# A change to a kernel

A Trainium2 kernel in Tile. Each change is traced through the code before it is run; then its result is given, and at the end why.

## The inputs

From the reference program:

~~~python
D_MODEL = 2048
BATCH = 1
SEQ = 256
DEPTH = 1
N_MIXERS = 3
PLE_DIM = 256
NORM_EPS = 1e-6
NEG_INF = -1e30
TINY = 1e-30
Q_BLOCK = 128
N_BUCKETS = 32
BUCKET_MAX_DIST = 2048
N_BIAS_HEADS = 16
LRU_WIDTH = D_MODEL
LRU_BLOCKS = 8
LRU_BLOCK_W = LRU_WIDTH // LRU_BLOCKS
CONV_W = 4
LRU_C = 8.0
DIL_PATTERNS = ((128, 1), (512, 4), (2048, 16))
N_DIL = len(DIL_PATTERNS)
DIL_HEADS = 16
DIL_HEAD_DIM = 64
DIL_WIDTH = DIL_HEADS * DIL_HEAD_DIM
DIL_IN_COLS = N_DIL * 3 * DIL_WIDTH + DIL_WIDTH
NSA_HEADS = 16
NSA_KV_GROUPS = 4
NSA_REP = NSA_HEADS // NSA_KV_GROUPS
NSA_HEAD_DIM = 128
NSA_WIDTH = NSA_HEADS * NSA_HEAD_DIM
NSA_KV_WIDTH = NSA_KV_GROUPS * NSA_HEAD_DIM
CMP_BLOCK = 32
CMP_STRIDE = 16
CMP_HIDDEN = 512
SEL_BLOCK = 64
SEL_TOPK = 16
WIN = 512
SEL_QCHUNK = 16
FORCE_BONUS = 1e4
NSA_SPLITS = (NSA_WIDTH,) + (NSA_KV_WIDTH,) * 6 + (3 * NSA_HEADS, NSA_WIDTH)
NSA_IN_COLS = sum(NSA_SPLITS)
CTX_LEN = 256
GRID_W = 64
D_CONV = D_MODEL // 2
CONV_WIDTH = 31
def setup_inputs(seed=0):
    out = dict(first_inputs(seed))
    for name, value in second_inputs(seed + 1).items():
        if name != "x":
            out[name + "_2"] = value
    return out
def setup_inputs(seed=0):
    import zlib
    import numpy as np
    out = dict(_drawn_inputs(seed))
    spreads = {}
    factors = {'a_b_r': 23.717,
     'a_b_i': 8.0,
     'ctx_2': 8.0,
     'c_ctx_2': 8.0,
     'b_mod_2': 2.765,
     'norm_pre_mix_2': 4.624,
     'norm_post_mix_2': 6.061,
     'norm_pre_mlp_2': 5.13,
     'norm_post_mlp_2': 6.042,
     'conv_dw_b_2': 42.97,
     'conv_ln_g_2': 52.377,
     'conv_ln_b_2': 200.0,
     'hgrn_lb_logits_2': 8.0,
     'hgrn_norm_g_2': 7.763}
    for name, (base, spread) in spreads.items():
        noise = np.random.default_rng([zlib.crc32(name.encode()), seed]).standard_normal(out[name].shape)
        drawn = base * np.exp(spread * noise) if base else spread * noise
        out[name] = jnp.asarray(drawn.astype(out[name].dtype))
    for name, factor in factors.items():
        out[name] = (out[name] * factor).astype(out[name].dtype)
    return out
~~~

## The kernel

This version passes the check below.

~~~python
from contextlib import ExitStack
import numpy as np
import concourse.bass as bass
import concourse.tile as tile
from concourse import mybir
from concourse._compat import with_exitstack
F32 = mybir.dt.float32
F32R = mybir.dt.float32r
BF16 = mybir.dt.bfloat16
U8 = mybir.dt.uint8
AF = mybir.ActivationFunctionType
OP = mybir.AluOpType
P = 128
T = 256
KT = 16
EPS = 1e-6
SCRATCH = {"res_d": (P, KT, T), "pp_d": (P, KT, T), "sil_d": (2, 2048)}
PRM = {}
def _prm_layout():
    off = 0
    for name, n in (
        ("norm_pre", 16), ("norm_post", 16), ("conv_w", 64), ("conv_b", 16),
        ("b_r", 16), ("b_i", 16), ("lam", 16), ("b_mod", 96),
        ("pre_mix", 16), ("post_mix", 16), ("pre_mlp", 16), ("post_mlp", 16),
        ("dw_w", 31 * 8), ("dw_b", 8), ("ln_g", 8), ("ln_b", 8),
        ("lb", 32), ("hg", 8),
    ):
        PRM[name] = (off, off + n)
        off += n
    return off
NPRM = _prm_layout()
class Bg:
    def __init__(self):
        self.q = []
    def add(self, gen):
        self.q.append(gen)
        return gen
    def run(self, budget):
        while self.q and budget > 0:
            try:
                budget -= next(self.q[0])
            except StopIteration:
                self.q.pop(0)
    def finish(self, gen):
        while gen in self.q:
            try:
                next(self.q[0])
            except StopIteration:
                self.q.pop(0)
@with_exitstack
def mixer_pair_kernel(ctx: ExitStack, tc: tile.TileContext, a):
    nc = tc.nc
    act, tt, ts, stt = nc.scalar.activation, nc.vector.tensor_tensor, nc.vector.tensor_scalar, nc.vector.scalar_tensor_tensor
    def pool(name, **kw):
        return ctx.enter_context(tc.tile_pool(name=name, **kw))
    class Scope:
        def __init__(self, name, side="left"):
            self.cm = tc.tile_pool(name=name, bufs=1, side=side)
            self.pool = self.cm.__enter__()
        def close(self):
            self.cm.__exit__(None, None, None)
    consts = pool("consts", bufs=1)
    wts = pool("wts", bufs=1)
    big = pool("big", bufs=1)
    scr = pool("scr", bufs=1)
    psum = pool("psum", bufs=1, space=bass.MemoryType.PSUM)
    def bank(tag="mm", bufs=4):
        return psum.tile([P, 512], F32, name="ps_" + tag, tag=tag, bufs=bufs)
    def s256(bufs=4):
        return scr.tile([P, T], F32, name="s256", tag="s256", bufs=bufs)
    def s512(bufs=2):
        return scr.tile([P, 512], F32, name="s512", tag="s512", bufs=bufs)
    prm = consts.tile([P, NPRM], F32, name="prm")
    ident = consts.tile([P, P], F32, name="ident")
    ones = consts.tile([P, P], F32, name="ones")
    nc.vector.memset(ones, 1.0)
    zer = consts.tile([P, T], F32, name="zer")
    nc.vector.memset(zer, 0.0)
    epsc = consts.tile([P, 1], F32, name="epsc")
    nc.vector.memset(epsc, EPS)
    def col(name, i=0, n=1):
        o = PRM[name][0] + i
        return prm[:, o:o + n]
    def derived(name, n):
        return consts.tile([P, n], F32, name=name)
    def fetch(src, halves=2):
        w = wts.tile([P, 1024 * halves], F32, name="w", tag="w", bufs=3)
        nc.sync.dma_start(w, src)
        H, L = [], []
        for i in range(halves):
            h = wts.tile([P, 1024], F32R, name="wh", tag="wh", bufs=4)
            l = wts.tile([P, 1024], F32R, name="wl", tag="wl", bufs=4)
            ws = w[:, i * 1024:(i + 1) * 1024]
            act(h, ws, AF.Copy)
            tt(l, ws, h.bitcast(F32), op=OP.subtract)
            H.append(h)
            L.append(l)
        return H, L
    def mm(out, HL, xs, ktn=KT, koff=0, woff=0):
        H, L = HL
        xh, xl = xs
        for k in range(ktn):
            b = woff + k
            hh = H[b // 8][:, (b % 8) * P:(b % 8 + 1) * P]
            ll = L[b // 8][:, (b % 8) * P:(b % 8 + 1) * P]
            nc.tensor.matmul(out, hh, xh[:, koff + k, :], start=k == 0, stop=False)
            nc.tensor.matmul(out, hh, xl[:, koff + k, :], start=False, stop=False)
            nc.tensor.matmul(out, ll, xh[:, koff + k, :], start=False, stop=k == ktn - 1)
    def mm_group(srcs, outs, xs, prepare=None):
        def part(q):
            HL = []
            for i in range(2):
                w = wts.tile([P, 1024], F32, name="w", tag="w", bufs=3)
                for j in range(2):
                    nc.sync.dma_start(w[:, j * 512:(j + 1) * 512], srcs[2 * i + j][:, q * 512:(q + 1) * 512])
                h = wts.tile([P, 1024], F32R, name="wh", tag="wh", bufs=4)
                l = wts.tile([P, 1024], F32R, name="wl", tag="wl", bufs=4)
                act(h, w, AF.Copy)
                tt(l, w, h.bitcast(F32), op=OP.subtract)
                HL.append((h, l))
            return HL
        parts = [part(0), part(1)]
        for q in range(4):
            if prepare is not None:
                prepare(q)
            for k in range(4 * q, 4 * q + 4):
                for m in range(4):
                    h, l = parts[q][m // 2]
                    c = slice((m % 2) * 512 + (k % 4) * P, (m % 2) * 512 + (k % 4 + 1) * P)
                    n = xs[0].shape[2]
                    nc.tensor.matmul(outs[m][:, :n], h[:, c], xs[0][:, k, :], start=k == 0, stop=False)
                    nc.tensor.matmul(outs[m][:, :n], h[:, c], xs[1][:, k, :], start=False, stop=False)
                    nc.tensor.matmul(outs[m][:, :n], l[:, c], xs[0][:, k, :], start=False, stop=k == KT - 1)
            if q + 2 < 4:
                parts.append(part(q + 2))
    def group_banks():
        return [bank(), bank(), bank("sc", 2), bank("sc", 2)]
    def pair(tag, n=KT, w=T):
        return (big.tile([P, n, w], F32R, name=tag + "h", tag=tag + "h"),
                big.tile([P, n, w], F32R, name=tag + "l", tag=tag + "l"))
    def split(hl, k, src):
        act(hl[0][:, k, :], src, AF.Copy)
        tt(hl[1][:, k, :], src, hl[0][:, k, :].bitcast(F32), op=OP.subtract)
    def newton(r, sq, v):
        nc.vector.reciprocal(r, sq)
        tt(sq, r, r, op=OP.mult)
        tt(sq, sq, v, op=OP.mult)
        stt(r, sq, -3.0, r, op0=OP.add, op1=OP.mult)
    def rstd(sqs, n):
        ps = bank("aux", 2)
        for h in range(2):
            for i, s in enumerate(sqs):
                nc.tensor.matmul(ps[:, h:h + 1], s[:, h * P:(h + 1) * P], ones[:, 0:1],
                                 start=i == 0, stop=i == len(sqs) - 1)
        sm = scr.tile([P, 8], F32, name="n_c", tag="n_c", bufs=2)
        sq, v, r = sm[:, 0:2], sm[:, 2:4], sm[:, 4:6]
        act(sq, ps[:, 0:2], AF.Sqrt, scale=1.0 / n, bias=epsc)
        ts(v, ps[:, 0:2], 1.0 / n, EPS, op0=OP.mult, op1=OP.add)
        newton(r, sq, v)
        out = bank("aux", 2)
        for h in range(2):
            nc.tensor.matmul(out[:, h * P:(h + 1) * P], r[:, h:h + 1].to_broadcast([P, P]), ident, start=True, stop=True)
        return out[:, :T]
    def rstd_wide(sq_, n):
        ps = bank("aux", 2)
        nc.tensor.matmul(ps, ones, sq_, start=True, stop=True)
        sq = s512()
        v = scr.tile([P, 512], F32, name="n_v", tag="n_v", bufs=1)
        r = scr.tile([P, 512], F32, name="n_r", tag="n_r", bufs=1)
        act(sq, ps, AF.Sqrt, scale=1.0 / n, bias=epsc)
        ts(v, ps, 1.0 / n, EPS, op0=OP.mult, op1=OP.add)
        newton(r, sq, v)
        return r
    class SqAcc:
        def __init__(self):
            self.acc = scr.tile([P, T], F32, name="sqacc", tag="sqacc", bufs=2)
            self.n = 0
            self.last = None
        def add(self, src):
            if self.n == 0:
                act(self.acc, src, AF.Square)
            else:
                self.flush()
                self.last = s256()
                act(self.last, src, AF.Square)
            self.n += 1
        def flush(self):
            if self.last is not None:
                tt(self.acc, self.acc, self.last, op=OP.add)
                self.last = None
        def parts(self):
            self.flush()
            return [self.acc]
    bg = Bg()
    rsc = Scope("res")
    res = rsc.pool.tile([P, KT, T], F32, name="res")
    plp = Scope("ple0")
    pt = s512().rearrange("p (k t) -> p k t", k=2)
    nc.sync.dma_start(pt, a["p"])
    pth = plp.pool.tile([P, 2, T], F32R, name="pth")
    ptl = plp.pool.tile([P, 2, T], F32R, name="ptl")
    act(pth, pt, AF.Copy)
    tt(ptl, pt, pth.bitcast(F32), op=OP.subtract)
    pp = plp.pool.tile([P, KT, T], F32, name="pp")
    for u in range(2):
        HL = fetch(a["ple_w_proj"][u])
        if u == 0:
            for i in range(4):
                nc.sync.dma_start(res[:, 4 * i:4 * i + 4, :], a["x"][:, 4 * i:4 * i + 4, :])
            nc.sync.dma_start(prm, a["prm"])
            nc.sync.dma_start(ident, a["ident"])
        for m in range(8):
            ps = bank()
            mm(ps[:, :T], HL, (pth, ptl), ktn=2, woff=2 * m)
            act(pp[:, 8 * u + m, :], ps[:, :T], AF.Copy, scale=0.5)
    nc.sync.dma_start(a["pp_d"], pp)
    plp.close()
    gpre = derived("gpre", 16)
    ts(gpre, col("norm_pre", 0, 16), -0.5, None, op0=OP.mult)
    gpost = derived("gpost", 16)
    ts(gpost, col("norm_post", 0, 16), -0.5, None, op0=OP.mult)
    sq = SqAcc()
    for k in range(KT):
        sq.add(res[:, k, :])
    r2 = rstd(sq.parts(), 2048)
    U = pair("A")
    def u_tiles(q):
        for k in range(4 * q, 4 * q + 4):
            t = s256()
            stt(t, res[:, k, :], gpre[:, k:k + 1], r2, op0=OP.mult, op1=OP.mult)
            split(U, k, t)
    sp4 = derived("sp4", 16)
    sn4 = derived("sn4", 16)
    hbr = derived("hbr", 16)
    hbi = derived("hbi", 16)
    def lru_params():
        e = derived("sp_e", 16)
        s = derived("sp_s", 16)
        s2 = derived("sp_s2", 16)
        lam = col("lam", 0, 16)
        ts(s, lam, -1.0, None, op0=OP.mult)
        tt(e, s, lam, op=OP.min)
        act(e, e, AF.Exp)
        ts(sp4, s, 0.0, None, op0=OP.max)
        ts(s, e, 2.0, None, op0=OP.add)
        nc.vector.reciprocal(s2, s)
        tt(s, e, s2, op=OP.mult)
        tt(s2, s, s, op=OP.mult)
        ts(e, s2, 1.0 / 17, 1.0 / 15, op0=OP.mult, op1=OP.add)
        for d in (13, 11, 9, 7, 5, 3, 1):
            tt(e, e, s2, op=OP.mult)
            ts(e, e, 1.0 / d, None, op0=OP.add)
        tt(e, e, s, op=OP.mult)
        stt(sp4, e, 2.0, sp4, op0=OP.mult, op1=OP.add)
        ts(sp4, sp4, 4.0, None, op0=OP.mult)
        ts(sn4, sp4, -1.0, None, op0=OP.mult)
        ts(hbr, col("b_r", 0, 16), 0.5, None, op0=OP.mult)
        ts(hbi, col("b_i", 0, 16), 0.5, None, op0=OP.mult)
    lru_params()
    mod = derived("mod", 96)
    modc = derived("modc", 32)
    parts = derived("parts", 2 * 128)
    def silu_rows():
        t = scr.tile([16, 2, P], F32, name="sil", tag="sil")
        for i, n in enumerate(("c", "c_ctx")):
            nc.sync.dma_start(t[:, i, :], a[n].rearrange("(k p) -> k p", p=P))
        th = scr.tile([16, 2, P], F32, name="silt", tag="silt")
        act(th, t, AF.Tanh, scale=0.5)
        ts(th, th, 0.5, 0.5, op0=OP.mult, op1=OP.add)
        tt(t, t, th, op=OP.mult)
        for i in range(2):
            nc.sync.dma_start(a["sil_d"][i].rearrange("(k p) -> k p", p=P), t[:, i, :])
    def dots(js, jx, pl, bufs=2):
        for i in range(2):
            rows = {}
            for s_, jj in ((0, js), (1, jx)):
                if jj:
                    rows[s_] = pl.tile([P, 1024], F32, name="row", tag=f"row{s_}", bufs=1)
                    src = a["sil_d"][s_, i * 1024:(i + 1) * 1024]
                    nc.sync.dma_start(rows[s_], bass.AP(tensor=src.tensor, offset=src.offset, ap=[[0, P], [1, 1024]]))
            for j in sorted(set(js) | set(jx)):
                w = pl.tile([P, 1024], F32, name="wm", tag="wm", bufs=bufs)
                nc.sync.dma_start(w, a["w_mod"][j][:, i * 1024:(i + 1) * 1024])
                for s_, jj in ((0, js), (1, jx)):
                    if j in jj:
                        junk = pl.tile([P, 1024], BF16, name="junk", tag="junk", bufs=1)
                        o = i * 128 + s_ * 96 + j
                        stt(junk, w, 1.0, rows[s_], op0=OP.mult, op1=OP.mult, accum_out=parts[:, o:o + 1])
                        yield 1150
        for s_, jj, dst in ((0, js, mod), (1, jx, modc)):
            if jj:
                lo, n = jj[0], len(jj)
                o = s_ * 96 + lo
                tt(dst[:, lo:lo + n], parts[:, o:o + n], parts[:, 128 + o:128 + o + n], op=OP.add)
                tt(dst[:, lo:lo + n], dst[:, lo:lo + n], col("b_mod", lo, n), op=OP.add)
    silu_rows()
    ph = Scope("mod1", "right")
    mod_gen = bg.add(dots(range(32), range(16), ph.pool))
    lru = Scope("lru")
    Y = pair("B")
    XB, XC, AA, BT, HH = {}, {}, {}, {}, {}
    def xb_units(j, pss=None):
        xbp = lru.pool.tile([P, 2, T + 4], F32, name="xbp", tag="xbp", bufs=1)
        nc.vector.memset(xbp[:, :, 0:3], 0.0)
        for i in range(2):
            m = 2 * j + i
            if pss is None:
                HL = fetch(a["a_w_in"][m])
                ps = bank()
                mm(ps[:, :T], HL, U)
            else:
                ps = pss[i]
            act(xbp[:, i, 3:T + 3], ps[:, :T], AF.Copy)
            if pss is None:
                bg.run(2200)
        xc = lru.pool.tile([P, 2, T], F32, name="xc", tag="xc", bufs=2)
        xch = lru.pool.tile([P, 2, T], F32R, name="xch", tag="xch", bufs=2)
        xcl = lru.pool.tile([P, 2, T], F32R, name="xcl", tag="xcl", bufs=2)
        for i in range(2):
            m = 2 * j + i
            act(xc[:, i, :], xbp[:, i, 0:T], AF.Identity, scale=col("conv_w", m), bias=col("conv_b", m))
            for q in range(1, 4):
                stt(xc[:, i, :], xbp[:, i, q:q + T], col("conv_w", 16 * q + m), xc[:, i, :], op0=OP.mult, op1=OP.add)
        act(xch, xc, AF.Copy)
        tt(xcl, xc, xch.bitcast(F32), op=OP.subtract)
        XC[j] = (xc, xch, xcl)
    def ri_unit(j):
        xc, xch, xcl = XC.pop(j)
        HL = fetch(a["a_w_ri"][j], 1)
        th = lru.pool.tile([P, 2, 2, T], F32, name="th", tag="th", bufs=1)
        for g in range(2):
            for i in range(2):
                ps = bank()
                mm(ps[:, :T], HL, (xch, xcl), ktn=2, woff=g * 4 + i * 2)
                act(th[:, g, i, :], ps[:, :T], AF.Tanh, scale=0.5,
                    bias=(hbr if g == 0 else hbi)[:, 2 * j + i:2 * j + i + 1])
        aa = lru.pool.tile([P, 2, T], F32, name="aa", tag="aa", bufs=1)
        pw = lru.pool.tile([P, 2, T], F32, name="pw", tag="pw", bufs=2)
        for i in range(2):
            m = 2 * j + i
            act(aa[:, i, :], th[:, 0, i, :], AF.Exp, scale=sn4[:, m:m + 1], bias=sn4[:, m:m + 1])
            act(pw[:, i, :], th[:, 0, i, :], AF.Tanh, scale=sp4[:, m:m + 1], bias=sp4[:, m:m + 1])
        sqa = th[:, 0]
        act(sqa, aa, AF.Square)
        stt(pw, sqa, 1.0, pw, op0=OP.add, op1=OP.mult)
        act(pw, pw, AF.Sqrt, scale=0.25)
        bt = th[:, 1]
        stt(bt, bt, 1.0, xc, op0=OP.add, op1=OP.mult)
        tt(bt, bt, pw, op=OP.mult)
        hh = pw
        for i in range(2):
            nc.vector.tensor_tensor_scan(hh[:, i, :], aa[:, i, :], bt[:, i, :], 0.0, op0=OP.mult, op1=OP.add)
        HH[j] = hh
    def gate_units(j):
        hh = HH.pop(j)
        for i in range(2):
            m = 2 * j + i
            HL = fetch(a["a_w_in"][16 + m])
            ps = bank()
            mm(ps[:, :T], HL, U)
            th = s256()
            act(th, ps[:, :T], AF.Tanh, scale=0.5)
            stt(th, th, 1.0, ps[:, :T], op0=OP.add, op1=OP.mult)
            stt(th, th, 0.5, hh[:, i, :], op0=OP.mult, op1=OP.mult)
            split(Y, m, th)
            bg.run(2200)
    pss = group_banks()
    mm_group([a["a_w_in"][m] for m in range(4)], pss, U, u_tiles)
    xb_units(0, pss[0:2])
    xb_units(1, pss[2:4])
    for j in range(8):
        ri_unit(j)
        if j + 2 < 8:
            xb_units(j + 2)
        gate_units(j)
    lru.close()
    yph = Scope("y1")
    y = yph.pool.tile([P, KT, T], F32, name="y1")
    sq = SqAcc()
    for m in range(16):
        HL = fetch(a["a_w_out"][m])
        ps = bank()
        mm(ps[:, :T], HL, Y)
        act(y[:, m, :], ps[:, :T], AF.Copy, scale=gpost[:, m:m + 1])
        sq.add(ps[:, :T])
        bg.run(2600)
    r2 = rstd(sq.parts(), 2048)
    h1 = pair("A")
    def h1_tiles(q):
        for k in range(4 * q, 4 * q + 4, 2):
            yk, xk = y[:, k:k + 2, :], res[:, k:k + 2, :]
            tt(yk, yk, r2[:, None, :].to_broadcast([P, 2, T]), op=OP.mult)
            tt(xk, xk, yk, op=OP.add)
            act(h1[0][:, k:k + 2, :], xk, AF.Copy)
            tt(h1[1][:, k:k + 2, :], xk, h1[0][:, k:k + 2, :].bitcast(F32), op=OP.subtract)
    pss = group_banks()
    mm_group([a["ple_w_gate"][m] for m in range(4)], pss, h1, h1_tiles)
    yph.close()
    plp = Scope("ple")
    pp = plp.pool.tile([P, KT, T], F32, name="pp")
    nc.sync.dma_start(pp, a["pp_d"])
    sq = SqAcc()
    for m in range(16):
        if m < 4:
            ps = pss[m]
        else:
            HL = fetch(a["ple_w_gate"][m])
            ps = bank()
            mm(ps[:, :T], HL, h1)
        th = s256()
        act(th, ps[:, :T], AF.Tanh, scale=0.5)
        stt(th, th, 1.0, pp[:, m, :], op0=OP.add, op1=OP.mult)
        tt(res[:, m, :], res[:, m, :], th, op=OP.add)
        sq.add(res[:, m, :])
        if m >= 4:
            bg.run(2800)
    plp.close()
    bg.finish(mod_gen)
    hpre = derived("hpre", 16)
    ts(hpre, col("pre_mix", 0, 16), -0.5, None, op0=OP.mult)
    gm = derived("gm", 16)
    stt(gm, mod[:, 16:32], 1.0, hpre, op0=OP.add, op1=OP.mult)
    gc_ = derived("gc_", 16)
    ph.close()
    def modulated(dst, src, r, g, sh, ks):
        for k in ks:
            t = s256()
            stt(t, src[:, k, :], g[:, k:k + 1], r, op0=OP.mult, op1=OP.mult)
            act(dst[0][:, k, :], t, AF.Identity, bias=sh[:, k:k + 1])
            stt(dst[1][:, k, :], t, sh[:, k:k + 1], dst[0][:, k, :].bitcast(F32), op0=OP.add, op1=OP.subtract)
    r2 = rstd(sq.parts(), 2048)
    X = pair("A")
    pss = group_banks()
    mm_group([a["w_cvg"][m] for m in range(4)], pss, X,
             lambda q: modulated(X, res, r2, gm, mod[:, 0:16], range(4 * q, 4 * q + 4)))
    nc.sync.dma_start(a["res_d"], res)
    rsc.close()
    cx = Scope("ctx", "right")
    xc_t = cx.pool.tile([P, KT, T], F32, name="ctx")
    for i in range(2):
        nc.sync.dma_start(xc_t[:, 8 * i:8 * i + 8, :], a["ctx"][:, 8 * i:8 * i + 8, :])
    C = pair("B")
    def ctx_prep():
        yield from dots([], range(16, 32), cx.pool)
        stt(gc_, modc[:, 16:32], 1.0, hpre, op0=OP.add, op1=OP.mult)
        sq = SqAcc()
        for k in range(KT):
            sq.add(xc_t[:, k, :])
            yield 350
        r = rstd(sq.parts(), 2048)
        rc = cx.pool.tile([P, T], F32, name="rc")
        nc.vector.tensor_copy(rc, r)
        yield 3500
        for k in range(KT):
            modulated(C, xc_t, rc, gc_, modc[:, 0:16], [k])
            yield 700
    ctx_gen = bg.add(ctx_prep())
    hq = Scope("hq")
    CV = hq.pool.tile([P, 8, T], F32, name="CV")
    Q = hq.pool.tile([P, 8, T], F32, name="Q")
    def conv_task(t, src):
        o = CV[:, t, :]
        if t < 4:
            o4 = o.rearrange("p (r w) -> p r w", r=4)
            for j in range(31):
                if j == 0:
                    ts(o4, src[:, :, 0:64], col("dw_w", t), col("dw_b", t), op0=OP.mult, op1=OP.add)
                else:
                    stt(o4, src[:, :, j:j + 64], col("dw_w", 8 * j + t), o4, op0=OP.mult, op1=OP.add)
                yield 350
        else:
            ts(o, src, col("dw_w", 8 * 15 + t), col("dw_b", t), op0=OP.mult, op1=OP.add)
            yield 220
            for d in (1, 2, 3):
                n = T - 64 * d
                stt(o[:, 0:n], src[:, 64 * d:T], col("dw_w", 8 * (15 + d) + t), o[:, 0:n], op0=OP.mult, op1=OP.add)
                stt(o[:, 64 * d:T], src[:, 0:n], col("dw_w", 8 * (15 - d) + t), o[:, 64 * d:T], op0=OP.mult, op1=OP.add)
                yield 2 * n + 130
    def cv_units(t, pss=None):
        for i in range(2):
            if pss is None:
                HL = fetch(a["w_cvg"][2 * t + i])
                ps = bank()
                mm(ps[:, :T], HL, X)
            else:
                ps = pss[i]
            if i == 0:
                cv = s256()
                act(cv, ps[:, :T], AF.Copy, scale=0.5)
            else:
                th = s256()
                act(th, ps[:, :T], AF.Tanh, scale=0.5)
            if pss is None:
                bg.run(2600)
        if t < 4:
            u = hq.pool.tile([P, 4, 94], F32, name="up", tag="up", bufs=4)
            nc.vector.memset(u, 0.0)
            stt(u[:, :, 15:79], th.rearrange("p (r w) -> p r w", r=4), 1.0,
                cv.rearrange("p (r w) -> p r w", r=4), op0=OP.add, op1=OP.mult)
        else:
            u = hq.pool.tile([P, T], F32, name="uv", tag="uv", bufs=2)
            stt(u, th, 1.0, cv, op0=OP.add, op1=OP.mult)
        if t < 4:
            bg.add(conv_task(t, u))
        else:
            for _ in conv_task(t, u):
                pass
    lbt = derived("lbt", 16)
    lbe = derived("lbe", 16)
    c1 = derived("c1", 16)
    c2 = derived("c2", 16)
    c2n = derived("c2n", 16)
    l0, l1 = col("lb", 0, 16), col("lb", 16, 16)
    tt(lbt, l0, l1, op=OP.max)
    tt(c1, l0, lbt, op=OP.subtract)
    tt(c2, l1, lbt, op=OP.subtract)
    act(c1, c1, AF.Exp)
    act(c2, c2, AF.Exp)
    tt(c2, c1, c2, op=OP.add)
    nc.vector.reciprocal(lbe, c2)
    tt(lbt, c1, lbe, op=OP.mult)
    ts(c1, lbt, 0.5, 0.5, op0=OP.mult, op1=OP.add)
    ts(c2, lbt, -0.5, 0.5, op0=OP.mult, op1=OP.add)
    ts(c2n, c2, -1.0, None, op0=OP.mult)
    hng = derived("hng", 8)
    ts(hng, col("hg", 0, 8), -0.25, None, op0=OP.mult)
    masks = consts.tile([P, 7, P], U8, name="masks")
    for o, n in ((0, 4), (4, 3)):
        mk = s512()[:, :n * P].rearrange("p (l t) -> p l t", l=n)
        nc.sync.dma_start(mk, a["masks"][:, o:o + n, :])
        nc.vector.tensor_copy(masks[:, o:o + n, :], mk)
    def q_unit(h):
        HL = fetch(a["w_q"][h])
        ps = bank()
        mm(ps[:, :T], HL, X)
        th = s256()
        act(th, ps[:, :T], AF.Tanh, scale=0.5)
        q_ = s256()
        act(q_, ps[:, :T], AF.Copy, scale=0.5 * P ** -0.5)
        stt(Q[:, h, :], th, 1.0, q_, op0=OP.add, op1=OP.mult)
        bg.run(2600)
    def i_units(g):
        V = hpl.tile([P, 2, 512], F32, name="V", tag="V", bufs=1)
        VC = hpl.tile([P, 2, 512], F32, name="VC", tag="VC", bufs=1)
        acc = {}
        for u in range(4):
            H, L = fetch(a["w_i"][4 * g + u])
            for s, xs in ((0, X), (1, C)):
                for b in range(2):
                    if u == 0:
                        acc[s, b] = bank()
                    for k in range(4):
                        kk = 4 * u + k
                        hh = H[k // 2][:, (k % 2) * 512:(k % 2 + 1) * 512]
                        ll = L[k // 2][:, (k % 2) * 512:(k % 2 + 1) * 512]
                        xh = xs[0][:, kk, b * P:(b + 1) * P]
                        xl = xs[1][:, kk, b * P:(b + 1) * P]
                        nc.tensor.matmul(acc[s, b], xh, hh, start=kk == 0, stop=False)
                        nc.tensor.matmul(acc[s, b], xh, ll, start=False, stop=False)
                        nc.tensor.matmul(acc[s, b], xl, hh, start=False, stop=kk == 15)
            bg.run(7000)
        for s, dst in ((0, V), (1, VC)):
            for b in range(2):
                act(dst[:, b, :], acc[s, b], AF.Copy)
        return V, VC
    def half(x, arr, b, side):
        return x[:, arr].rearrange("p h t -> p (h t)").rearrange("p (n s b) -> p n s b", s=2, b=b)[:, :, side, :]
    def hgrn_task(hp, V, VC, ZY, FT, FC):
        q2 = Q[:, 2 * hp:2 * hp + 2, :]
        def vcol(v, b, h):
            o = ((2 * hp + h) % 4) * P
            return v[:, b, o:o + P]
        S0p = bank("aux", 2)
        for h in range(2):
            for d in range(2):
                pr = hpl.tile([P, T + 1], F32, name="pr", tag="pr", bufs=1)
                ks = hpl.tile([P, T], F32, name="ks", tag="ks", bufs=1)
                if d == 0:
                    nc.vector.memset(pr[:, T:T + 1], 1.0)
                    nc.vector.tensor_tensor_scan(pr[:, T - 1::-1], FC[:, 0, h, ::-1], zer, 1.0, op0=OP.mult, op1=OP.add)
                    stt(ks, FC[:, 0, h, :], 1.0, pr[:, 1:T + 1], op0=OP.subtract, op1=OP.mult)
                else:
                    nc.vector.memset(pr[:, 0:1], 1.0)
                    nc.vector.tensor_tensor_scan(pr[:, 1:T + 1], FC[:, 1, h, :], zer, 1.0, op0=OP.mult, op1=OP.add)
                    stt(ks, FC[:, 1, h, :], 1.0, pr[:, 0:T], op0=OP.subtract, op1=OP.mult)
                pt_ = bank("sc", 2)
                for b in range(2):
                    nc.tensor.transpose(pt_[:, b * P:(b + 1) * P], ks[:, b * P:(b + 1) * P], ident)
                kst = hpl.tile([P, T], F32, name="kst", tag="kst", bufs=1)
                act(kst, pt_[:, :T], AF.Copy)
                o_ = S0p[:, (2 * h + d) * P:(2 * h + d + 1) * P]
                for b in range(2):
                    nc.tensor.matmul(o_, kst[:, b * P:(b + 1) * P], vcol(VC, b, h), start=b == 0, stop=b == 1)
                yield 900
        S0 = hpl.tile([P, 512], F32, name="S0", tag="S0", bufs=1)
        act(S0, S0p, AF.Copy, scale=-1.0)
        tt(ZY[:, 0], q2, FT[:, 1], op=OP.mult)
        tt(ZY[:, 2], q2, FT[:, 0], op=OP.mult)
        yield 1200
        Kt = hpl.tile([P, 512], F32, name="Kt", tag="Kt", bufs=1)
        tt(Kt.rearrange("p (h t) -> p h t", h=2), ZY[:, 1], ZY[:, 3], op=OP.add)
        SC = hpl.tile([P, 2, 4, P], F32, name="SC", tag="SC", bufs=1)
        def scores(Kt, rhs):
            sp = bank("sc", 2)
            for h in range(2):
                for k in range(2):
                    o = h * T + k * P
                    nc.tensor.matmul(sp[:, o:o + P], Kt[:, o:o + P], rhs(h, k), start=True, stop=True)
            return sp
        sp = scores(Kt, lambda h, k: q2[:, h, k * P:(k + 1) * P])
        act(SC[:, :, 0:4:3, :], sp.rearrange("p (h k t) -> p h k t", h=2, k=2), AF.Copy)
        yield 700
        TT = FT
        z0 = ZY[:, 0, 0, 0:P]
        pd = list(list(z0.ap)[0])
        arr = 2 * T
        for lv in range(7):
            b = 1 << lv
            def diag(a0, off, n):
                return bass.AP(tensor=z0.tensor, offset=z0.offset + a0 * arr + off,
                               ap=[pd, [2 * b, n // (2 * b)], [2 * arr + b, 2], [1, b]])
            Kt = hpl.tile([P, 512], F32, name="Kt", tag="Kt", bufs=1)
            act(Kt.rearrange("p (n s j) -> p n s j", s=2, j=b), diag(1, 0, 512), AF.Copy)
            sp = scores(Kt, lambda h, k: diag(0, h * T + k * P, P))
            for h in range(2):
                nc.vector.copy_predicated(SC[:, h, 0:4:3, :], masks[:, lv, None, :].to_broadcast([P, 2, P]),
                                          sp[:, h * T:(h + 1) * T].rearrange("p (k t) -> p k t", k=2))
            yield 700
            n = 512 // (2 * b)
            def tot(d, side):
                v = TT[:, d].rearrange("p h n -> p (h n)").rearrange("p (n s) -> p n s", s=2)
                return v[:, :, side, None].to_broadcast([P, n, b])
            for arr_, side, d in ((2, 1, 0), (0, 0, 1), (1, 0, 0), (3, 1, 1)):
                z = half(ZY, arr_, b, side)
                tt(z, z, tot(d, 1 - side), op=OP.mult)
            T2 = hpl.tile([P, 2, 2, T // (2 * b)], F32, name=f"T{2 * b}", tag=f"T{2 * b}", bufs=1)
            v = TT.rearrange("p d h n -> p (d h n)").rearrange("p (n s) -> p n s", s=2)
            tt(T2.rearrange("p d h n -> p (d h n)"), v[:, :, 0], v[:, :, 1], op=OP.mult)
            TT = T2
            yield 1600
        sp = bank("sc", 2)
        for h in range(2):
            nc.tensor.matmul(sp[:, h * T:h * T + P], ZY[:, 1, h, 0:P], ZY[:, 2, h, P:T], start=True, stop=True)
            nc.tensor.matmul(sp[:, h * T + P:(h + 1) * T], ZY[:, 3, h, P:T], ZY[:, 0, h, 0:P], start=True, stop=True)
        act(SC[:, :, 1:3, :], sp.rearrange("p (h k t) -> p h k t", h=2, k=2), AF.Copy)
        for h in range(2):
            ts(ZY[:, 2, h, P:T], ZY[:, 2, h, P:T], TT[:, 0, h, 0:1], None, op0=OP.mult)
            ts(ZY[:, 0, h, 0:P], ZY[:, 0, h, 0:P], TT[:, 1, h, 1:2], None, op0=OP.mult)
        yield 700
        op_ = bank("aux", 2)
        for h in range(2):
            o = op_[:, h * T:(h + 1) * T]
            for b in range(2):
                nc.tensor.matmul(o, vcol(V, b, h), SC[:, h, 2 * b:2 * b + 2, :], start=b == 0, stop=False)
            nc.tensor.matmul(o, S0[:, 2 * h * P:(2 * h + 1) * P], ZY[:, 2, h, :], start=False, stop=False)
            nc.tensor.matmul(o, S0[:, (2 * h + 1) * P:(2 * h + 2) * P], ZY[:, 0, h, :], start=False, stop=True)
        sqo = s512()
        act(q2, op_.rearrange("p (h t) -> p h t", h=2), AF.Copy)
        act(sqo, op_, AF.Square)
        yield 300
        r = rstd_wide(sqo, P)
        yield 6000
        for h in range(2):
            hd = 2 * hp + h
            stt(Q[:, hd, :], Q[:, hd, :], hng[:, hd:hd + 1], r[:, h * T:(h + 1) * T], op0=OP.mult, op1=OP.mult)
        yield 1500
    def head_units(hp, V, VC):
        ZY = hpl.tile([P, 4, 2, T], F32, name="ZY", tag="ZY", bufs=1)
        FT = hpl.tile([P, 2, 2, T], F32, name="FT", tag="FT", bufs=1)
        FC = hpl.tile([P, 2, 2, T], F32, name="FC", tag="FC", bufs=1)
        for d in range(2):
            for h in range(2):
                hd = 2 * hp + h
                HL = fetch(a["w_ff" if d == 0 else "w_fb"][hd])
                ps = bank()
                mm(ps[:, :T], HL, X)
                mm(ps[:, T:], HL, C)
                th = s512()
                act(th, ps, AF.Tanh, scale=0.5)
                ci = 8 * d + hd
                a1, a2, a2n = c1[:, ci:ci + 1], c2[:, ci:ci + 1], c2n[:, ci:ci + 1]
                ts(FT[:, d, h, :], th[:, :T], a2, a1, op0=OP.mult, op1=OP.add)
                ts(ZY[:, 1 + 2 * d, h, :], th[:, :T], a2n, a2, op0=OP.mult, op1=OP.add)
                ts(FC[:, d, h, :], th[:, T:], a2, a1, op0=OP.mult, op1=OP.add)
                bg.run(7000)
        return bg.add(hgrn_task(hp, V, VC, ZY, FT, FC))
    cv_units(0, pss[0:2])
    cv_units(1, pss[2:4])
    for t in range(2, 8):
        cv_units(t)
    for h in range(8):
        q_unit(h)
    bg.finish(ctx_gen)
    cx.close()
    hgs = Scope("hg", "right")
    hpl = hgs.pool
    vv = i_units(0)
    g0 = head_units(0, *vv)
    g1 = head_units(1, *vv)
    bg.finish(g1)
    vv = i_units(1)
    g2 = head_units(2, *vv)
    g3 = head_units(3, *vv)
    lg = derived("lg", 8)
    lbh = derived("lbh", 8)
    ts(lg, col("ln_g", 0, 8), -0.25, None, op0=OP.mult)
    ts(lbh, col("ln_b", 0, 8), 0.5, None, op0=OP.mult)
    def ln_task():
        sm = s256()
        tt(sm, CV[:, 0, :], CV[:, 1, :], op=OP.add)
        for t in range(2, 8):
            tt(sm, sm, CV[:, t, :], op=OP.add)
        ps = bank("aux", 2)
        nc.tensor.matmul(ps[:, :T], ones, sm, start=True, stop=True)
        mu = s256()
        act(mu, ps[:, :T], AF.Copy, scale=1.0 / 1024)
        yield 2600
        sq = SqAcc()
        for t in range(8):
            tt(CV[:, t, :], CV[:, t, :], mu, op=OP.subtract)
            sq.add(CV[:, t, :])
        r2 = rstd(sq.parts(), 1024)
        yield 5000
        for t in range(8):
            z = s256()
            stt(z, CV[:, t, :], lg[:, t:t + 1], r2, op0=OP.mult, op1=OP.mult)
            th = s256()
            act(th, z, AF.Tanh, bias=lbh[:, t:t + 1])
            act(z, z, AF.Identity, bias=lbh[:, t:t + 1])
            stt(CV[:, t, :], th, 1.0, z, op0=OP.add, op1=OP.mult)
            yield 700
    def g_unit(h):
        HL = fetch(a["w_g"][h])
        ps = bank()
        mm(ps[:, :T], HL, X)
        th = s256()
        act(th, ps[:, :T], AF.Tanh, scale=0.5)
        stt(th, th, 1.0, ps[:, :T], op0=OP.add, op1=OP.mult)
        tt(Q[:, h, :], Q[:, h, :], th, op=OP.mult)
    ln_gen = bg.add(ln_task())
    for h in range(6):
        g_unit(h)
        bg.run(3500)
    bg.finish(ln_gen)
    g_unit(6)
    g_unit(7)
    hgs.close()
    mg = Scope("mg", "right")
    CS = (mg.pool.tile([P, 8, T], F32R, name="csh"), mg.pool.tile([P, 8, T], F32R, name="csl"))
    OH = (mg.pool.tile([P, 8, T], F32R, name="ozh"), mg.pool.tile([P, 8, T], F32R, name="ozl"))
    M = pair("B")
    TG = {}
    def gate_unit(m, w):
        HL = fetch(a[w][m])
        ps = bank()
        mm(ps[:, :T], HL, X)
        TG[w, m] = mg.pool.tile([P, T], F32, name="tg", tag="tg", bufs=6)
        act(TG[w, m], ps[:, :T], AF.Tanh, scale=0.5)
        bg.run(2600)
    def po_unit(m):
        HL = fetch(a["w_po"][m])
        yc = bank()
        mm(yc[:, :T], HL, CS, ktn=8)
        yh = bank()
        mm(yh[:, :T], HL, OH, ktn=8, woff=8)
        tg, th = TG.pop(("w_gc", m)), TG.pop(("w_gh", m))
        stt(tg, tg, 1.0, yc[:, :T], op0=OP.add, op1=OP.mult)
        stt(th, th, 1.0, yh[:, :T], op0=OP.add, op1=OP.mult)
        tt(tg, tg, th, op=OP.add)
        act(M[0][:, m, :], tg, AF.Copy, scale=0.5)
        stt(M[1][:, m, :], tg, 0.5, M[0][:, m, :].bitcast(F32), op0=OP.mult, op1=OP.subtract)
        bg.run(1300)
    gate_unit(0, "w_gc")
    gate_unit(0, "w_gh")
    for t in range(8):
        split(CS, t, CV[:, t, :])
    for t in range(8):
        split(OH, t, Q[:, t, :])
    hq.close()
    ph = Scope("mod2")
    mod_a = bg.add(dots(range(32, 48), [], ph.pool, 3))
    mod_b = bg.add(dots(range(48, 80), [], ph.pool, 3))
    for m in range(16):
        if m < 15:
            gate_unit(m + 1, "w_gc")
            gate_unit(m + 1, "w_gh")
        po_unit(m)
    mg.close()
    bg.finish(mod_a)
    gam = derived("gam", 16)
    stt(gam, col("post_mix", 0, 16), -0.5, mod[:, 32:48], op0=OP.mult, op1=OP.mult)
    yph = Scope("y2")
    y = yph.pool.tile([P, KT, T], F32, name="y2")
    rsc = Scope("res2", "right")
    res = rsc.pool.tile([P, KT, T], F32, name="res2")
    nc.sync.dma_start(res, a["res_d"])
    sq = SqAcc()
    for m in range(16):
        HL = fetch(a["w_out"][m])
        ps = bank()
        mm(ps[:, :T], HL, M)
        act(y[:, m, :], ps[:, :T], AF.Copy, scale=gam[:, m:m + 1])
        sq.add(ps[:, :T])
        bg.run(2600)
    bg.finish(mod_b)
    hml = derived("hml", 16)
    ts(hml, col("pre_mlp", 0, 16), -0.5, None, op0=OP.mult)
    gml = derived("gml", 16)
    stt(gml, mod[:, 64:80], 1.0, hml, op0=OP.add, op1=OP.mult)
    shf = mod[:, 48:64]
    H2 = pair("A", KT, T + 2)
    shb = shf[:, :, None].to_broadcast([P, KT, 2])
    act(H2[0][:, :, T:], shb, AF.Copy)
    tt(H2[1][:, :, T:], shb, H2[0][:, :, T:].bitcast(F32), op=OP.subtract)
    r2 = rstd(sq.parts(), 2048)
    sq = SqAcc()
    def h2_tiles(q):
        for k in range(4 * q, 4 * q + 4, 2):
            yk, xk = y[:, k:k + 2, :], res[:, k:k + 2, :]
            tt(yk, yk, r2[:, None, :].to_broadcast([P, 2, T]), op=OP.mult)
            tt(xk, xk, yk, op=OP.add)
            for j in (k, k + 1):
                act(H2[0][:, j, :T], res[:, j, :], AF.Copy, scale=gml[:, j:j + 1])
                stt(H2[1][:, j, :T], res[:, j, :], gml[:, j:j + 1], H2[0][:, j, :T].bitcast(F32),
                    op0=OP.mult, op1=OP.subtract)
                sq.add(res[:, j, :])
    pss = group_banks()
    mm_group([a["mlp_w1"][m] for m in range(4)], pss, H2, h2_tiles)
    r2p = rstd(sq.parts(), 2048)
    yph.close()
    ph.close()
    acp = Scope("acc")
    rr = acp.pool.tile([P, T], F32, name="rr")
    nc.vector.tensor_copy(rr, r2p)
    acc = acp.pool.tile([P, KT, T], F32, name="acc")
    mod_c = bg.add(dots(range(80, 96), [], acp.pool))
    sq = SqAcc()
    gaf = derived("gaf", 16)
    for c in range(4):
        Hd = pair("B")
        for m in range(16):
            if c == 0 and m < 4:
                ps = pss[m]
            else:
                HL = fetch(a["mlp_w1"][16 * c + m])
                ps = bank()
                mm(ps[:, :T + 2], HL, H2)
            sc1 = acp.pool.tile([P, 1], F32, name="sc1", tag="sc1", bufs=4)
            nc.vector.tensor_copy(sc1, ps[:, T:T + 1])
            t = s256()
            tt(t, ps[:, :T], rr, op=OP.mult)
            act(t, t, AF.Relu, bias=sc1)
            act(t, t, AF.Square)
            split(Hd, m, t)
            if not (c == 0 and m < 4):
                bg.run(1500)
        for m in range(16):
            HL = fetch(a["mlp_w2"][16 * c + m])
            ps = bank()
            mm(ps[:, :T], HL, Hd)
            if c == 0:
                act(acc[:, m, :], ps[:, :T], AF.Copy)
            else:
                tt(acc[:, m, :], acc[:, m, :], ps[:, :T], op=OP.add)
            if c == 3:
                sq.add(acc[:, m, :])
                act(acc[:, m, :], acc[:, m, :], AF.Copy, scale=gaf[:, m:m + 1])
            bg.run(1500)
        if c == 2:
            bg.finish(mod_c)
            stt(gaf, col("post_mlp", 0, 16), -0.5, mod[:, 80:96], op0=OP.mult, op1=OP.mult)
    r2 = rstd(sq.parts(), 2048)
    for k in range(0, KT, 4):
        yk, xk = acc[:, k:k + 4, :], res[:, k:k + 4, :]
        tt(yk, yk, r2[:, None, :].to_broadcast([P, 4, T]), op=OP.mult)
        tt(xk, xk, yk, op=OP.add)
        nc.sync.dma_start(a["out"][:, k:k + 4, :], xk)
    acp.close()
    rsc.close()
def _cols(v):
    return np.ascontiguousarray(np.asarray(v).reshape(-1, P).T)
def _act(x):
    x = np.asarray(x)
    n = x.shape[1] // P
    return np.ascontiguousarray(x.reshape(x.shape[0], n, P).transpose(2, 1, 0))
def _wt(w):
    k, m = w.shape
    return np.ascontiguousarray(w.reshape(k // P, P, m // P, P).transpose(2, 1, 0, 3)).reshape(m // P, P, k)
def _layout(i):
    g = {k: np.asarray(v) for k, v in i.items()}
    d = {}
    lb = g["hgrn_lb_logits_2"]
    prm = {
        "norm_pre": g["norm_pre"][0], "norm_post": g["norm_post"][0], "conv_w": g["a_conv_w"][0].reshape(-1),
        "conv_b": g["a_conv_b"][0], "b_r": g["a_b_r"][0].reshape(-1), "b_i": g["a_b_i"][0].reshape(-1),
        "lam": g["a_lam"][0], "b_mod": g["b_mod_2"][0], "pre_mix": g["norm_pre_mix_2"][0],
        "post_mix": g["norm_post_mix_2"][0], "pre_mlp": g["norm_pre_mlp_2"][0], "post_mlp": g["norm_post_mlp_2"][0],
        "dw_w": g["conv_dw_w_2"][0].reshape(-1), "dw_b": g["conv_dw_b_2"][0], "ln_g": g["conv_ln_g_2"][0],
        "ln_b": g["conv_ln_b_2"][0], "lb": lb.transpose(1, 0, 2).reshape(-1), "hg": g["hgrn_norm_g_2"][0],
    }
    d["prm"] = np.concatenate([_cols(prm[n]) for n in PRM], axis=1)
    d["x"] = _act(g["x"][0])
    d["ctx"] = _act(g["ctx_2"][0])
    d["p"] = _act(g["p"][0, 0])
    d["c"] = np.ascontiguousarray(g["c_2"][0])
    d["c_ctx"] = np.ascontiguousarray(g["c_ctx_2"])
    d["w_mod"] = np.ascontiguousarray(g["w_mod_2"][0].T).reshape(96, P, 2048)
    d["a_w_in"] = _wt(g["a_w_in"][0])
    ri = np.stack([g["a_w_r"][0], g["a_w_i"][0]], axis=1)
    d["a_w_ri"] = np.ascontiguousarray(ri.reshape(8, 2, 2, P, 2, P).transpose(0, 3, 1, 4, 2, 5)).reshape(8, P, 1024)
    d["a_w_out"] = _wt(g["a_w_out"][0])
    d["ple_w_proj"] = np.ascontiguousarray(
        _wt(g["ple_w_proj"][0]).reshape(2, 8, P, T).transpose(0, 2, 1, 3)).reshape(2, P, 2048)
    d["ple_w_gate"] = _wt(g["ple_w_gate"][0])
    w = g["w_in_2"][0]
    d["w_i"] = np.ascontiguousarray(
        w[:, :1024].reshape(4, 4, P, 2, 512).transpose(3, 0, 2, 1, 4)).reshape(8, P, 2048)
    for n, o, m in (("w_ff", 1024, 1024), ("w_fb", 2048, 1024), ("w_q", 3072, 1024), ("w_g", 4096, 1024),
                    ("w_gc", 7168, 2048), ("w_gh", 9216, 2048)):
        d[n] = _wt(w[:, o:o + m])
    d["w_cvg"] = np.stack([_wt(w[:, 5120:6144]), _wt(w[:, 6144:7168])], axis=1).reshape(16, P, 2048)
    d["w_po"] = np.concatenate([_wt(g["conv_pw_w_2"][0]), _wt(g["hgrn_out_w_2"][0])], axis=2)
    d["w_out"] = _wt(g["w_out_2"][0])
    d["mlp_w1"] = _wt(g["mlp_w1_2"][0])
    d["mlp_w2"] = np.concatenate([_wt(g["mlp_w2_2"][0][c * 2048:(c + 1) * 2048]) for c in range(4)], axis=0)
    d["ident"] = np.eye(P, dtype=np.float32)
    s = np.arange(P)
    xor = s[:, None] ^ s[None, :]
    d["masks"] = np.stack([((xor >> l) == 1) for l in range(7)], axis=1).astype(np.float32)
    return {k: np.ascontiguousarray(v) for k, v in d.items()}
def kernel(**inputs):
    import concourse.bacc as _bacc
    from concourse.bass_utils import run_bass_kernel_spmd as _run
    arrays = _layout(inputs)
    nc = _bacc.Bacc("TRN2", target_bir_lowering=False, num_devices=1)
    aps = {n: nc.dram_tensor("in_" + n, v.shape, mybir.dt.from_np(v.dtype), kind="ExternalInput").ap()
           for n, v in arrays.items()}
    aps["out"] = nc.dram_tensor("out", (P, KT, T), F32, kind="ExternalOutput").ap()
    for n, shape in SCRATCH.items():
        aps[n] = nc.dram_tensor(n, shape, F32, kind="Internal").ap()
    with tile.TileContext(nc) as tc:
        mixer_pair_kernel(tc, aps)
    r = _run(nc, [{"in_" + n: v for n, v in arrays.items()}], core_ids=[0])
    out = np.asarray(r.results[0]["out"])
    return np.ascontiguousarray(out.transpose(2, 1, 0)).reshape(1, T, 2048)
~~~

## The check

Each version is built for the chip and then run in the instruction-level simulator with its race detector on. The run must end, and the outputs must be finite and agree with the reference within bounds. A version can fail by a data race, a semaphore race, a deadlock, NaN or inf, wrong values, a read of memory that it has not written, or a refusal by the build. The simulator fills memory that was never written with NaN and refuses most reads of bytes that still belong to an earlier tile. Tile gives a tile its slot at its first write; tiles of one tag take their slots in the order in which the code first writes them, while other ready work may be reordered; a deadlock over slots is found when the kernel is built.

## Change 1, to the kernel above

~~~diff
--- before.py
+++ after.py
@@ -83,19 +83,21 @@
         return prm[:, o:o + n]
     def derived(name, n):
         return consts.tile([P, n], F32, name=name)
+    def fetch_half(src):
+        w = wts.tile([P, 1024], F32, name="w", tag="w", bufs=4)
+        if isinstance(src, list):
+            n = 1024 // len(src)
+            for j, s_ in enumerate(src):
+                nc.sync.dma_start(w[:, j * n:(j + 1) * n], s_)
+        else:
+            nc.sync.dma_start(w, src)
+        h = wts.tile([P, 1024], F32R, name="wh", tag="wh", bufs=4)
+        l = wts.tile([P, 1024], F32R, name="wl", tag="wl", bufs=4)
+        act(h, w, AF.Copy)
+        tt(l, w, h.bitcast(F32), op=OP.subtract)
+        return h, l
     def fetch(src, halves=2):
-        w = wts.tile([P, 1024 * halves], F32, name="w", tag="w", bufs=3)
-        nc.sync.dma_start(w, src)
-        H, L = [], []
-        for i in range(halves):
-            h = wts.tile([P, 1024], F32R, name="wh", tag="wh", bufs=4)
-            l = wts.tile([P, 1024], F32R, name="wl", tag="wl", bufs=4)
-            ws = w[:, i * 1024:(i + 1) * 1024]
-            act(h, ws, AF.Copy)
-            tt(l, ws, h.bitcast(F32), op=OP.subtract)
-            H.append(h)
-            L.append(l)
-        return H, L
+        return tuple(zip(*[fetch_half(src[:, i * 1024:(i + 1) * 1024]) for i in range(halves)]))
     def mm(out, HL, xs, ktn=KT, koff=0, woff=0):
         H, L = HL
         xh, xl = xs
@@ -108,17 +110,7 @@
             nc.tensor.matmul(out, ll, xh[:, koff + k, :], start=False, stop=k == ktn - 1)
     def mm_group(srcs, outs, xs, prepare=None):
         def part(q):
-            HL = []
-            for i in range(2):
-                w = wts.tile([P, 1024], F32, name="w", tag="w", bufs=3)
-                for j in range(2):
-                    nc.sync.dma_start(w[:, j * 512:(j + 1) * 512], srcs[2 * i + j][:, q * 512:(q + 1) * 512])
-                h = wts.tile([P, 1024], F32R, name="wh", tag="wh", bufs=4)
-                l = wts.tile([P, 1024], F32R, name="wl", tag="wl", bufs=4)
-                act(h, w, AF.Copy)
-                tt(l, w, h.bitcast(F32), op=OP.subtract)
-                HL.append((h, l))
-            return HL
+            return [fetch_half([srcs[2 * i + j][:, q * 512:(q + 1) * 512] for j in range(2)]) for i in range(2)]
         parts = [part(0), part(1)]
         for q in range(4):
             if prepare is not None:
@@ -166,7 +158,7 @@
         nc.tensor.matmul(ps, ones, sq_, start=True, stop=True)
         sq = s512()
         v = scr.tile([P, 512], F32, name="n_v", tag="n_v", bufs=1)
-        r = scr.tile([P, 512], F32, name="n_r", tag="n_r", bufs=1)
+        r = s512()
         act(sq, ps, AF.Sqrt, scale=1.0 / n, bias=epsc)
         ts(v, ps, 1.0 / n, EPS, op0=OP.mult, op1=OP.add)
         newton(r, sq, v)
@@ -192,6 +184,7 @@
             self.flush()
             return [self.acc]
     bg = Bg()
+    bgm = Bg()
     rsc = Scope("res")
     res = rsc.pool.tile([P, KT, T], F32, name="res")
     plp = Scope("ple0")
@@ -261,10 +254,10 @@
     modc = derived("modc", 32)
     parts = derived("parts", 2 * 128)
     def silu_rows():
-        t = scr.tile([16, 2, P], F32, name="sil", tag="sil")
+        t = s256()[0:16].rearrange("k (s p) -> k s p", s=2)
         for i, n in enumerate(("c", "c_ctx")):
             nc.sync.dma_start(t[:, i, :], a[n].rearrange("(k p) -> k p", p=P))
-        th = scr.tile([16, 2, P], F32, name="silt", tag="silt")
+        th = s256()[0:16].rearrange("k (s p) -> k s p", s=2)
         act(th, t, AF.Tanh, scale=0.5)
         ts(th, th, 0.5, 0.5, op0=OP.mult, op1=OP.add)
         tt(t, t, th, op=OP.mult)
@@ -283,7 +276,7 @@
                 nc.sync.dma_start(w, a["w_mod"][j][:, i * 1024:(i + 1) * 1024])
                 for s_, jj in ((0, js), (1, jx)):
                     if j in jj:
-                        junk = pl.tile([P, 1024], BF16, name="junk", tag="junk", bufs=1)
+                        junk = s512().bitcast(BF16)
                         o = i * 128 + s_ * 96 + j
                         stt(junk, w, 1.0, rows[s_], op0=OP.mult, op1=OP.mult, accum_out=parts[:, o:o + 1])
                         yield 1150
@@ -559,13 +552,14 @@
                         nc.tensor.matmul(acc[s, b], xh, ll, start=False, stop=False)
                         nc.tensor.matmul(acc[s, b], xl, hh, start=False, stop=kk == 15)
             bg.run(7000)
+            bgm.run(2300)
         for s, dst in ((0, V), (1, VC)):
             for b in range(2):
                 act(dst[:, b, :], acc[s, b], AF.Copy)
         return V, VC
     def half(x, arr, b, side):
         return x[:, arr].rearrange("p h t -> p (h t)").rearrange("p (n s b) -> p n s b", s=2, b=b)[:, :, side, :]
-    def hgrn_task(hp, V, VC, ZY, FT, FC):
+    def hgrn_task(hp, V, VC, ZY, FT, FC, TL):
         q2 = Q[:, 2 * hp:2 * hp + 2, :]
         def vcol(v, b, h):
             o = ((2 * hp + h) % 4) * P
@@ -633,7 +627,8 @@
             for arr_, side, d in ((2, 1, 0), (0, 0, 1), (1, 0, 0), (3, 1, 1)):
                 z = half(ZY, arr_, b, side)
                 tt(z, z, tot(d, 1 - side), op=OP.mult)
-            T2 = hpl.tile([P, 2, 2, T // (2 * b)], F32, name=f"T{2 * b}", tag=f"T{2 * b}", bufs=1)
+            o = 4 * (T - T // b)
+            T2 = TL[:, o:o + 4 * T // (2 * b)].rearrange("p (d h n) -> p d h n", d=2, h=2)
             v = TT.rearrange("p d h n -> p (d h n)").rearrange("p (n s) -> p n s", s=2)
             tt(T2.rearrange("p d h n -> p (d h n)"), v[:, :, 0], v[:, :, 1], op=OP.mult)
             TT = T2
@@ -668,6 +663,7 @@
         ZY = hpl.tile([P, 4, 2, T], F32, name="ZY", tag="ZY", bufs=1)
         FT = hpl.tile([P, 2, 2, T], F32, name="FT", tag="FT", bufs=1)
         FC = hpl.tile([P, 2, 2, T], F32, name="FC", tag="FC", bufs=1)
+        TL = hpl.tile([P, 4 * T], F32, name="TL", tag="TL", bufs=1)
         for d in range(2):
             for h in range(2):
                 hd = 2 * hp + h
@@ -683,7 +679,8 @@
                 ts(ZY[:, 1 + 2 * d, h, :], th[:, :T], a2n, a2, op0=OP.mult, op1=OP.add)
                 ts(FC[:, d, h, :], th[:, T:], a2, a1, op0=OP.mult, op1=OP.add)
                 bg.run(7000)
-        return bg.add(hgrn_task(hp, V, VC, ZY, FT, FC))
+                bgm.run(2300)
+        return bg.add(hgrn_task(hp, V, VC, ZY, FT, FC, TL))
     cv_units(0, pss[0:2])
     cv_units(1, pss[2:4])
     for t in range(2, 8):
@@ -694,6 +691,8 @@
     cx.close()
     hgs = Scope("hg", "right")
     hpl = hgs.pool
+    mod_a = bgm.add(dots(range(32, 48), [], hpl))
+    mod_b = bgm.add(dots(range(48, 64), [], hpl))
     vv = i_units(0)
     g0 = head_units(0, *vv)
     g1 = head_units(1, *vv)
@@ -744,6 +743,7 @@
     bg.finish(ln_gen)
     g_unit(6)
     g_unit(7)
+    bgm.finish(mod_b)
     hgs.close()
     mg = Scope("mg", "right")
     CS = (mg.pool.tile([P, 8, T], F32R, name="csh"), mg.pool.tile([P, 8, T], F32R, name="csl"))
@@ -778,15 +778,13 @@
         split(OH, t, Q[:, t, :])
     hq.close()
     ph = Scope("mod2")
-    mod_a = bg.add(dots(range(32, 48), [], ph.pool, 3))
-    mod_b = bg.add(dots(range(48, 80), [], ph.pool, 3))
+    mod_c = bg.add(dots(range(64, 80), [], ph.pool, 3))
     for m in range(16):
         if m < 15:
             gate_unit(m + 1, "w_gc")
             gate_unit(m + 1, "w_gh")
         po_unit(m)
     mg.close()
-    bg.finish(mod_a)
     gam = derived("gam", 16)
     stt(gam, col("post_mix", 0, 16), -0.5, mod[:, 32:48], op0=OP.mult, op1=OP.mult)
     yph = Scope("y2")
@@ -802,7 +800,7 @@
         act(y[:, m, :], ps[:, :T], AF.Copy, scale=gam[:, m:m + 1])
         sq.add(ps[:, :T])
         bg.run(2600)
-    bg.finish(mod_b)
+    bg.finish(mod_c)
     hml = derived("hml", 16)
     ts(hml, col("pre_mlp", 0, 16), -0.5, None, op0=OP.mult)
     gml = derived("gml", 16)
~~~

### Trace

1. The hunks, in order.
- `fetch_half`/`fetch`: tag `w` becomes [128,1024] fp32 with bufs=4 (was up to [128,2048], bufs=3). `wh` and `wl` are unchanged.
- `mm_group.part` calls `fetch_half` with two 512-column sources.
- `rstd_wide`: `r` moves from tag `n_r` to `s512` (bufs=2).
- A second queue, `bgm`, is added.
- `silu_rows`: `t` and `th` become 16-partition views of `s256` tiles.
- `dots`: `junk` becomes `s512().bitcast(BF16)`.
- `i_units` and `head_units` gain `bgm.run(2300)`.
- `hgrn_task`: the `T2` levels become slices of one tile `TL` [128,1024], bufs=1.
- `mod_a` (32..47) and `mod_b` (48..63) run in `hpl`; `bgm.finish(mod_b)` stands before `hgs.close()`.
- `mod_c` (64..79) runs in `mod2`, and the finishes move.

2. `fetch`. `zip(*[(h0,l0),(h1,l1)])` gives `((h0,h1),(l0,l1))`, which `H, L = HL` unpacks as before. With halves=1 it gives `((h0,),(l0,))`, and `mm` with woff at most 6, ktn=2 reads b ≤ 7, so `H[0]` only. In `part`, n=512 and source `2i+j` lands at columns j*512, the old layout. Each `w` is read by its own `act` and `tt` and then released, so four slots cycle.

3. `silu_rows`. The view is [16,2,128], 256 columns. The last `s256` tiles before it belong to `SqAcc` and were flushed in `sq.parts()`. Both tiles are fully written on 16 partitions before being read, and their last readers, the `tt` and the `sil_d` DMAs, depend on no later tile. Two of four slots are held briefly.

4. `TL` offsets, o = 4*(256 − 256/b), length 512/b: b=1 gives 0..512; b=2 gives 512..768; b=4 gives 768..896; b=64 gives 1008..1016. The ranges are disjoint and end below 1024. Level lv reads the range that level lv−1 wrote, and level 0 reads `FT`. The last `TT` is [128,2,2,2], so `TT[:, 1, h, 1:2]` is in range. The next task's `TL` is first written inside that task, and `bg` runs tasks one after another, so the earlier task's reads are all traced before it.

5. `junk` is [128,1024] bf16, the same shape as before, written by one VectorE `stt` and never read. It needs a free `s512` slot at that write. The question: can both slots be held by tiles whose remaining readers are traced later and cannot run first?

6. `rstd_wide` with three `s512` tiles. The caller has `sqo = s512()`, read only by `matmul(ps, ones, sq_, ...)`. `sq` takes the other slot at `act(sq, ps, AF.Sqrt...)`. `r` is first written by `reciprocal(r, sq)` and needs `sqo` released; that matmul is already upstream of `sq`. So `r` gets the slot of `sqo`. After `newton`, `sq` is released and `r` stays held across `yield 6000` until `stt(Q[:, hd, :], ..., r[:, h*T:(h+1)*T])`.

7. What is traced while `r` is held? Costs of one `hgrn_task`: 4×900=3600, +1200=4800, +700=5500, 7×2300 gives 21600, +700=22300, +300=22600, +6000=28600, +1500=30100.
For g0 inside `head_units(1)`, runs of 7000: run 1 ends at 7800 (lv0 done), run 2 at 15400 (5500+4×2300=14700 leaves 100, then 700), run 3 needs at least 22400: 21600, 22300, 22600, so it stops at `yield 300` with `sqo` written and its matmul untraced.

8. After run 3, `sqo` holds one slot. `bgm.run(2300)` writes two `junk` tiles through the other slot, each released after its own write. Trip 4 then writes `th = s512()` in that free slot, and its three `ts` readers are traced at once. Run 4 resumes: the matmul reads `sqo`; `sq` waits for a slot from `th` or `sqo`; `r` takes the other. Budget 7000−6000=1000 is left, so the `stt` pair reading `r` is traced in the same run. At no point do two tiles with late readers meet a third.

9. A coupling inside trip 4 needs a look: the readers of `th` write `FT`, `ZY`, `FC` of head pair 1, which have bufs=1, while g0 still holds `ZY`. Correction to step 8: this starts at trip 1. On trip 1 of `head_units(1)`, `ts(FT[:, d, h, :], th...)` waits for g0's `FT` to be released (lv0), and `ts(ZY[:, 1+2d, h, :], th...)` waits for g0's `ZY`, whose last readers are `matmul(o, S0[...], ZY[:, 0, h, :])` near cost 22300. So `th` of trip 1 holds a slot until g0 reaches its output matmuls. `th` of trip 2 takes the second slot and is held for the same reason.

10. In the version before, the `s512` write order was th1, th2, th3, `sqo`, th4, `sq`. th3 waits for th1, which waits for g0's `ZY` release, which needs no `s512` tile. `sqo` follows th3 and gets a slot once th2 is released. That chain resolves.

11. The new order is th1, junk, junk, th2, junk, junk, th3, `sqo`, junk, junk, th4, `sq`, `r`. With th1 held, the junks after it pass through the second slot, then th2 takes it. The junks after th2 wait until th1 is released. Does g0's progress to its `ZY` release need those junks? They write `parts` and read `wm` and `row0` only. They are VectorE instructions, but Tile places a tile's first write when its slot is free and may reorder other ready work, exactly the treatment the blocked `ts` writes get. g0's levels use `Kt`, `SC`, `TL`, banks `sc` and `aux`. The stalled `wm` loads wait on their own tag. No edge leads from g0's `ZY` readers back to `s512`, so th1 is released, then junks, th3 and `sqo` follow. `sq` and `r` come after th4, whose readers need only the new `FT`, `ZY` and `FC`, by then allotted.

12. g1 runs whole in `bg.finish(g1)`. g2 inside `head_units(3)` repeats steps 7 to 11. g3 runs under `bg.run(3500)`, where `g_unit` and `ln_task` use `s256` only, so `r` held across `yield 6000` meets no `s512` tile.

13. `bgm` counts. Each run(2300) gives two yields; 8 runs in `i_units` and 16 in `head_units` give 48 of 64 yields. `bgm.finish(mod_b)` drains the queue front first, so both tails that write `mod[:, 32:48]` and `mod[:, 48:64]` are traced before `hgs.close()`. `gam` reads 32:48 later; `shf` reads 48:64 later; `gml` reads 64:80 after `bg.finish(mod_c)`. `parts` columns i*128+j stay disjoint. The second `mod_c =` rebinding comes after that finish.

14. Space per partition in the `hg` phase. Added: `row0` 4096, `wm` 2×4096, total 12288. `TL` is 4096 against the old levels 2048+1024+512+256+128+64+32=4064. Removed: `w` 24576→16384 (8192), `n_r` 2048, `sil` and `silt` 1024 each, total 12288. Net growth is 32 bytes. Total in KiB: wts 48, big about 64.3, scr 10.1, consts about 6, hq 16+6, hg 8+8+4+4+4+1+1+1+2+2+4+12=51; about 201.5 against roughly 208. Other phases only shrink.

15. Weighing. No indexing, ordering or space fault was found. The riskiest new access is `junk = s512()...` sharing two slots with `th` tiles blocked on `ZY`; it is closed by g0's last `ZY` read, `matmul(o, S0[...], ZY[:, 0, h, :], ... stop=True)`, needing no `s512` slot. The remaining risks are a slot deadlock at build, then space. The version is expected to pass.

Verdict before the run: it passes the check (chance of passing: 73 in 100).

### Result

The version passed the check.

## Why change 1 passed

A near version deadlocked:

~~~text
DeadlockException: Deadlock detected!
Tile FT_8454 (needed by I-8568, InstTensorScalarPtr from kernel.py::678) is waiting for a slot of tag 'FT' (without tag= or offset=, a tile's tag is its name) of pool 'hg' (bufs=1); all of that tag's slots are held by FT_7942.
Tile ZY_8453 (needed by I-8569, InstTensorScalarPtr from kernel.py::679) is waiting for a slot of tag 'ZY' (without tag= or offset=, a tile's tag is its name) of pool 'hg' (bufs=1); all of that tag's slots are held by ZY_7941.
Tile TL_7944 (needed by I-8646, InstTensorTensor from kernel.py::633) is waiting for a slot of tag 'FC' of pool 'hg' (bufs=1); all of that tag's slots are held by FC_8455.
[cut]
~~~

From that version to this one:

~~~diff
--- before.py
+++ after.py
@@ -159,5 +159,5 @@
         sq = s512()
         v = scr.tile([P, 512], F32, name="n_v", tag="n_v", bufs=1)
-        r = scr.tile([P, 512], F32, name="n_r", tag="n_r", bufs=1)
+        r = s512()
         act(sq, ps, AF.Sqrt, scale=1.0 / n, bias=epsc)
         ts(v, ps, 1.0 / n, EPS, op0=OP.mult, op1=OP.add)
@@ -277,5 +277,5 @@
                 for s_, jj in ((0, js), (1, jx)):
                     if j in jj:
-                        junk = pl.tile([P, 1024], BF16, name="junk", tag="junk", bufs=1)
+                        junk = s512().bitcast(BF16)
                         o = i * 128 + s_ * 96 + j
                         stt(junk, w, 1.0, rows[s_], op0=OP.mult, op1=OP.mult, accum_out=parts[:, o:o + 1])
@@ -664,5 +664,5 @@
         FT = hpl.tile([P, 2, 2, T], F32, name="FT", tag="FT", bufs=1)
         FC = hpl.tile([P, 2, 2, T], F32, name="FC", tag="FC", bufs=1)
-        TL = hpl.tile([P, 4 * T], F32, name="TL", tag="FC", bufs=1)
+        TL = hpl.tile([P, 4 * T], F32, name="TL", tag="TL", bufs=1)
         for d in range(2):
             for h in range(2):
~~~

The weak place is the new tile `TL`, and its own tag keeps it right: `tag="TL", bufs=1`. `TL` is first written inside `hgrn_task`, at level 0, by `tt(T2.rearrange(...), v[:, :, 0], v[:, :, 1])`, which is also the last read of `FT`. Under its own tag it waits only for the previous task's `TL`, whose reads are all traced earlier.

The deciding rule is the check's: a tile gets its slot at its first write, and tiles of one tag are first written in code order.

The near version had `tag="FC"`. The next `head_units` call writes `ts(FC[:, d, h, :], ...)` on trip 1, before its `bg.run(7000)` traces the earlier task's level 0. The message shows the outcome:
- FC_8455 holds the one `FC` slot, and TL_7944 waits for it.
- FT_8454 and ZY_8453 wait for FT_7942 and ZY_7941, which the stalled task cannot release.

The message is cut. The closing link is likely `s512`: the `th` tiles of trips 1 and 2 hold both slots until FT_8454 and ZY_8453 are placed, so trips 3 and 4 never finish writing FC_8455. That build gave no program.

The waits on `FT` and `ZY` remain in the passing version. They resolve because the earlier task needs no slot held by the next unit's tiles before releasing them. The chip was not run.

The trace in hindsight. Steps 4 and 11 decided it; step 4 closed the `TL` slot without noting that the separate tag is what does so.

Step 8, "At no point do two tiles with late readers meet a third", is false: th1 and th2 block the next `junk`, as steps 9 and 11 found.

Step 14 undercounts:
- "scr 10.1" is 12352 bytes, 12.1 KiB.
- "consts about 6" is about 8480 bytes, 8.3 KiB.
- "hq 16+6" omits `uv`: 24448 bytes, 23.9 KiB.
- "about 201.5" is about 212480 bytes, 207.5 KiB, against roughly 208.

The margin is about 0.5 KiB; the 32-byte net growth is right. The pass settles the slot-deadlock and space doubts for this build.

To carry over. When a new tile joins a bufs=1 pool used by a generator interleaved with the next unit, list the first writes of its tag in traced order, and check that no later unit's tile takes the slot before the earlier task's write. Recount every pool in bytes, small tags included, when tiles move into the fullest phase.
